# A change to a kernel

A Trainium2 kernel in Tile. Each change is traced through the code before it is run; then its result is given, and at the end why.

## The inputs

From the reference program:

~~~python
D_MODEL = 1024
BATCH = 1
SEQ = 1024
DEPTH = 1
DEC_BATCH = 8
DEC_SEQ = 4
PAST_LEN = 4096
PAGE_SIZE = 128
ATTN_WIDTH = D_MODEL // 2
HEAD_DIM = 64
N_HEADS = ATTN_WIDTH // HEAD_DIM
N_KV_HEADS = 2
GROUP = N_HEADS // N_KV_HEADS
KV_WIDTH = N_KV_HEADS * HEAD_DIM
WINDOW = 128
POOL_WIDTH = D_MODEL - ATTN_WIDTH
POOL_WINDOWS = (2, 4, 8, 16)
N_POOL_GROUPS = len(POOL_WINDOWS)
POOL_GROUP_WIDTH = POOL_WIDTH // N_POOL_GROUPS
POOL_STATE = max(POOL_WINDOWS) - 1
IN_WIDTH = ATTN_WIDTH + 2 * KV_WIDTH + POOL_WIDTH
MIX_WIDTH = ATTN_WIDTH + POOL_WIDTH
D_FF = ((8 * D_MODEL + 3 * 256 - 1) // (3 * 256)) * 256
PLE_DIM = 256
EPS = 1e-6
kernel_name = "hymba_pool_swa_sink_decoder_step"
_drawn_inputs = setup_inputs
def setup_inputs(seed: int = 0) -> dict:
    key = jax.random.key(seed)
    ks = jax.random.split(key, 24)
    f32 = jnp.float32
    def nrm(k, shape, scale):
        return jax.random.normal(k, shape, f32) * scale
    def gain(k, shape):
        return 1.0 + 0.1 * jax.random.normal(k, shape, f32)
    return {
        "x_prompt": nrm(ks[0], (BATCH, SEQ, D_MODEL), 1.0),
        "x_sample": nrm(ks[1], (DEC_BATCH, DEC_SEQ, D_MODEL), 1.0),
        "p_prompt": nrm(ks[2], (DEPTH, BATCH, SEQ, PLE_DIM), 1.0),
        "p_sample": nrm(ks[3], (DEPTH, DEC_BATCH, DEC_SEQ, PLE_DIM), 1.0),
        "cache_k": nrm(ks[4], (DEPTH, DEC_BATCH, WINDOW, N_KV_HEADS, HEAD_DIM), 1.0),
        "cache_v": nrm(ks[5], (DEPTH, DEC_BATCH, WINDOW, N_KV_HEADS, HEAD_DIM), 1.0),
        "state_pool": nrm(ks[6], (DEPTH, DEC_BATCH, POOL_STATE, POOL_WIDTH), 1.0),
        "norm_mix_pre": gain(ks[7], (DEPTH, D_MODEL)),
        "norm_mix_post": gain(ks[8], (DEPTH, D_MODEL)),
        "norm_ffn_pre": gain(ks[9], (DEPTH, D_MODEL)),
        "norm_ffn_post": gain(ks[10], (DEPTH, D_MODEL)),
        "w_in": nrm(ks[11], (DEPTH, D_MODEL, IN_WIDTH), D_MODEL ** -0.5),
        "w_out": nrm(ks[12], (DEPTH, MIX_WIDTH, D_MODEL), MIX_WIDTH ** -0.5),
        "attn_sinks": nrm(ks[13], (DEPTH, N_HEADS), 0.5),
        "w_pool": nrm(ks[14], (DEPTH, N_POOL_GROUPS, POOL_GROUP_WIDTH, POOL_GROUP_WIDTH), POOL_GROUP_WIDTH ** -0.5),
        "pool_scale": gain(ks[15], (DEPTH, POOL_WIDTH)),
        "w_gate": nrm(ks[16], (DEPTH, D_MODEL, D_FF), D_MODEL ** -0.5),
        "w_up": nrm(ks[17], (DEPTH, D_MODEL, D_FF), D_MODEL ** -0.5),
        "w_down": nrm(ks[18], (DEPTH, D_FF, D_MODEL), D_FF ** -0.5),
        "w_ple": nrm(ks[19], (DEPTH, PLE_DIM, D_MODEL), PLE_DIM ** -0.5),
        "w_ple_gate": nrm(ks[20], (DEPTH, D_MODEL, D_MODEL), D_MODEL ** -0.5),
    }
def setup_inputs(seed=0):
    import zlib
    import numpy as np
    out = dict(_drawn_inputs(seed))
    spreads = {}
    factors = {'attn_sinks': 8.0}
    for name, (base, spread) in spreads.items():
        noise = np.random.default_rng([zlib.crc32(name.encode()), seed]).standard_normal(out[name].shape)
        drawn = base * np.exp(spread * noise) if base else spread * noise
        out[name] = __import__('jax').numpy.asarray(drawn.astype(out[name].dtype))
    for name, factor in factors.items():
        out[name] = (out[name] * factor).astype(out[name].dtype)
    return out
~~~

## The kernel

This version passes the check below. Parts that the changes do not touch are left out, as marked.

~~~python
from contextlib import ExitStack
import numpy as np
import concourse.bass as bass
import concourse.tile as tile
from concourse import mybir
from concourse._compat import with_exitstack
from concourse.masks import make_identity
F32 = mybir.dt.float32
F32R = mybir.dt.float32r
AF = mybir.ActivationFunctionType
ALU = mybir.AluOpType
AX = mybir.AxisListType
P = 128
D = 1024
KC = D // P
SEQ = 1024
NDEC, DSEQ = 8, 4
T = SEQ + NDEC * DSEQ
G = 3
N = T // G
NS = (N,) * G
OFF = tuple(N * g for g in range(G + 1))
NX = N
TB = 3
WIN = 128
NB = SEQ // WIN
PW = (2, 4, 8, 16)
PST = 15
FFC = 22
SLAB = 4
NSLAB = FFC // SLAB
REST = FFC - SLAB * NSLAB
AHEAD = 3
LOOK = 4
PLE = 256
EPS = 1e-6
NEG = -1.0e30
UPRE = 16
UEXT = PST + DSEQ
ULEN = UPRE + SEQ + NDEC * UEXT
W_PAIRS = 4
W_RAW = 3
WARM = 8
A_SLOTS = 30
@with_exitstack
def trunk_kernel(
    ctx: ExitStack,
    tc: tile.TileContext,
    x,
    p,
    w_in,
    w_out_a,
    w_out_b,
    w_pool,
    w_gu,
    w_dn,
    w_dl,
    w_pg,
    w_ple,
    gains,
    pscale,
    sink_p,
    sink_d,
    masks,
    dmask,
    pfix,
    ck,
    cv,
    st,
    y_o,
    kp_o,
    vp_o,
    pp_o,
    ks_o,
    vs_o,
    vn_o,
    ps_o,
):
    nc = tc.nc
    te, ve, se, ge = nc.tensor, nc.vector, nc.scalar, nc.gpsimd
    cpool = ctx.enter_context(tc.tile_pool(name="cpool", bufs=1))
    wpool = ctx.enter_context(tc.tile_pool(name="wpool", bufs=1))
    apool = ctx.enter_context(tc.tile_pool(name="apool", bufs=1))
    spool = ctx.enter_context(tc.tile_pool(name="spool", bufs=2))
    psum = ctx.enter_context(tc.tile_pool(name="psum", bufs=8, space=bass.MemoryType.PSUM))
    dpool = ctx.enter_context(tc.tile_pool(name="dpool", bufs=1, space=bass.MemoryType.DRAM))
    cnt = [0]
    def nm(s):
        cnt[0] += 1
        return f"{s}{cnt[0]}"
    def act_tile(shape, dt=F32, s="a"):
        return apool.tile(shape, dt, tag="a", bufs=A_SLOTS, name=nm(s))
    def half(g, dt=F32, s="h"):
        return act_tile([P, 4, NS[g]], dt, s)
    pinned = [False]
    def mt(out, src):
        ins = te.transpose(out, src, ident)
        if pinned[0]:
            tc.keep_in_program_order(ins)
    def mm(*args, **kw):
        ins = te.matmul(*args, **kw)
        if pinned[0]:
            tc.keep_in_program_order(ins)
    def bank():
        return psum.tile([P, 512], F32, tag="b", name=nm("b"))
    def tmp(n, s="t", dt=F32):
        return spool.tile([P, n], dt, tag="tmp", bufs=6, name=nm(s), padded_shape=[P, NX])
    def const(shape, src=None, s="c", dt=F32):
        t = cpool.tile(shape, dt, name=nm(s))
        if src is not None:
            nc.scalar.dma_start(t, src)
        return t
    gn = const([P, 4, KC], gains)
    psc, skp, skd = const([P, 4]), const([P, 8]), const([P, 2])
    ident = const([P, P])
    make_identity(nc, ident)
    diag = const([P, TB, P])
    lap = TB * P - N
    for i in range(TB - 1):
        ge.tensor_copy(diag[:, i, :], ident)
    ge.memset(diag[:, TB - 1, :], 0.0)
    ge.tensor_copy(diag[:, TB - 1, : P - lap], ident[:, lap:])
    ones = const([P, P])
    ge.memset(ones, 1.0)
    ones_r = const([P, P], dt=F32R)
    ge.tensor_copy(ones_r, ones)
    epst = const([P, 1])
    ge.memset(epst, EPS)
    plan = []
    fixed = [False]
    def fix(ins):
        if fixed[0]:
            tc.keep_in_program_order(ins)
    def split(hi, lo, src):
        fix(se.copy(hi, src))
        fix(ve.tensor_tensor(lo, src, hi.bitcast(F32), op=ALU.subtract))
    raws, pairs = {}, {}
    def w_load(j):
        if j >= len(plan) or j in raws:
            return
        src, shape = plan[j]
        t = wpool.tile(shape, F32, tag="wr", bufs=W_RAW, name=nm("wr"))
        nc.sync.dma_start(t, src)
        raws[j] = t
    def w_tile(shape, s):
        return wpool.tile(shape, F32R, tag="wp", bufs=2 * W_PAIRS, name=nm(s))
    def w_split(j):
        if j >= len(plan) or j in pairs:
            return
        w_load(j)
        shape = plan[j][1]
        hi, lo = w_tile(shape, "wh"), w_tile(shape, "wl")
        split(hi, lo, raws[j])
        pairs[j] = (hi, lo)
    lazy = [False]
    def weights(j, ahead=W_PAIRS - 1):
        for i in range(j, j + (0 if lazy[0] else ahead) + 1):
            w_split(i)
            w_load(i + 1)
        return pairs[j]
    def add_plan(src, shape):
        plan.append((src, shape))
        return len(plan) - 1
    U0 = [add_plan(w_in[6 + c], [P, KC, P]) for c in range(4)]
    WK = add_plan(w_in[0], [P, KC, P])
    WV = add_plan(w_in[1], [P, KC, P])
    WQ = [add_plan(w_in[2 + c], [P, KC, P]) for c in range(4)]
    WOP = [add_plan(w_out_a[1, j], [P, 4, 256]) for j in range(2)]
    WOA, WO = [[], []], [[None] * 4, [None] * 4]
# ... lines 170 to 174 left out
    ITEMS = []
    def item(kind, *js):
        ITEMS.append((kind, js))
        return len(ITEMS) - 1
    def direct_item(src, shape=(P, KC, P)):
        return item("direct", add_plan(src, list(shape)))
    def half_item(src):
        return item("half", add_plan(src, [P, KC, P]))
    def small_item(src):
        return item("small", add_plan(src, [P, 2, 256]))
    def seven_items(a1, a2, small=None):
        jg = direct_item(a1)
        more = () if small is None else (small_item(small),)
        ju = half_item(a2)
        return (jg, ju, item("sums", jg, ju), *more)
    STEPS = []
    def step(kind, *args):
        STEPS.append((kind, args))
    def s_one(s, i):
        c = SLAB * s + i
        step("one", s, i, (direct_item(w_gu[c, 0]), direct_item(w_gu[c, 1])))
    def s_pair(s, i):
        c = SLAB * s + i
        step("pair", s, i, seven_items(w_gu[c, 0], w_gu[c, 1]))
    def s_dn_one(s, *ts):
        for t in ts:
            step("dn_one", s, t, direct_item(w_dn[s, t // 2, t % 2]))
    def s_dn_pair(s, j):
        step("dn_pair", s, j, seven_items(w_dn[s, j, 0], w_dn[s, j, 1]))
    def s_dn_rest(*gs):
        step("dn_rest", gs, [direct_item(w_dl[j], (P, REST, 512)) for j in range(2)])
# ... lines 206 to 211 left out
    for s in range(NSLAB):
        for i in range(SLAB):
            s_pair(s, i)
            if s == 0 and i < 2:
                s_dn_one(AHEAD - 1, 2 * i, 2 * i + 1)
                if i == 1:
                    step("spill_sums")
            if s and i in (1, 2):
                s_dn_pair(s - 1, i - 1)
    s_pair(NSLAB, 0)
# ... lines 222 to 240 left out
    LATE = (6, 7, *range(6))
    wp = STEPS[-1][1][1][3]
    for m in LATE:
        if m < 6 and m % 2 == 0:
            wp = small_item(w_ple[m // 2])
        step("ple_one", m, wp, direct_item(w_pg[m]))
    made = {}
    def two_in_one(shape):
        t = w_tile([P, 2, shape[1] * shape[2]], "w2")
        return tuple(t[:, h, :].rearrange("p (a b) -> p a b", a=shape[1]) for h in range(2))
    def need(k, ahead=LOOK):
        for i in range(len(made), min(k + ahead + 1, len(ITEMS))):
            kind, js = ITEMS[i]
            if kind == "direct":
                w_split(js[0])
                made[i] = pairs[js[0]]
            elif kind == "half":
                w_load(js[0])
                hl = two_in_one([P, 4, P])
                split(*hl, raws[js[0]][:, 4:8, :])
                made[i] = hl
            elif kind == "small":
                w_load(js[0])
                hl = two_in_one([P, 2, 256])
                split(*hl, raws[js[0]])
                made[i] = hl
            else:
                made[i] = w_sums(*(raws[ITEMS[j][1][0]] for j in js))
            for kind, js in ITEMS[i + 1 : i + 3]:
                if kind != "sums":
                    w_load(js[0])
        return made[k]
    def gemm(ps, ops, start=True, stop=True):
        last = len(ops) - 1
        for i, (wh, wl, xh, xl) in enumerate(ops):
            mm(ps, wh, xh, start=start and i == 0, stop=False)
            mm(ps, wh, xl, start=False, stop=False)
            mm(ps, wl, xh, start=False, stop=stop and i == last)
    def ops8(w, xs):
        wh, wl = w
        return [
            (wh[:, k, :], wl[:, k, :], xs[k // 4][0][:, k % 4, :], xs[k // 4][1][:, k % 4, :])
            for k in range(KC)
        ]
    def rstd_first(acc):
        n = acc.shape[1]
        sm = bank()
        for i in range(TB):
            at = min(i * P, n - P)
            mm(sm[:, i : i + 1], acc[:, at : at + P], ones[:, 0:1], start=True, stop=True)
        sd = spool.tile([P, TB], F32, tag="sd", name=nm("sd"))
        fix(se.activation(sd, sm[:, :TB], AF.Sqrt, bias=epst, scale=1.0 / D))
        fix(ve.reciprocal(sd, sd))
        hl = spool.tile([P, 2, TB], F32R, tag="hl", name=nm("hl"))
# ... lines 295 to 298 left out
        for h in range(2):
            dg = dg2[:, h]
            fix(
                ve.tensor_tensor(
                    dg, diag, hl[:, h].bitcast(F32).unsqueeze(2).to_broadcast([P, TB, P]), op=ALU.mult
                )
            )
            dgs.append(dg.rearrange("p i k -> p (i k)"))
        yield 6, 14
        ps = bank()
        for h in range(2):
            mm(ps[:, :n], ones_r, dgs[h][:, :n], start=h == 0, stop=h == 1)
        return ps[:, :n]
    def rstd_steps(acc, wait=14):
        w = acc.shape[1] // 4
        sm = bank()
        for j in range(4):
            mm(sm[32 * j : 32 * j + 32, :w], ones[:, :32], acc[:, j * w : (j + 1) * w], start=True, stop=True)
        t = act_tile([P, 2 * (TB * P + w)], F32R, "dg")
        dgs = [t[:, h * TB * P : h * TB * P + 4 * w] for h in range(2)]
        hl = t[:, 2 * TB * P :].rearrange("p (h k) -> p h k", h=2)
        sd = spool.tile([P, w], F32, tag="sw", name=nm("sw"))
        se.activation(sd, sm[:, :w], AF.Sqrt, bias=epst, scale=1.0 / D)
        ve.reciprocal(sd, sd)
        ve.tensor_copy(hl[:, 0], sd)
        ve.tensor_tensor(hl[:, 1], sd, hl[:, 0].bitcast(F32), op=ALU.subtract)
        lead = ident[:, ::32].unsqueeze(2).to_broadcast([P, 4, w])
        for h in range(2):
            part = hl[:, h].bitcast(F32).unsqueeze(1).to_broadcast([P, 4, w])
            ve.tensor_tensor(dgs[h].rearrange("p (i k) -> p i k", i=4), lead, part, op=ALU.mult)
        yield 6, wait
        ps = bank()
        for h in range(2):
            mm(ps[:, : 4 * w], ones_r, dgs[h], start=h == 0, stop=h == 1)
        return ps[:, : 4 * w]
    def acc_rows():
        t = act_tile([P, 4, NX], s="acc")
        return [t[:, g, : NS[g]] for g in range(G)]
    def sum_halves(sqs, acc, eng=ve):
        a, b = sqs
        fix(eng.tensor_tensor(a, a, b, op=ALU.add))
        fix(eng.tensor_tensor(a[:, 0:2, :], a[:, 0:2, :], a[:, 2:4, :], op=ALU.add))
        fix(eng.tensor_tensor(acc, a[:, 0, :], a[:, 1, :], op=ALU.add))
    def bc4(r):
        return r.unsqueeze(1).to_broadcast([P, 4, r.shape[1]])
    def load(dst, src):
        tc.keep_in_program_order(nc.sync.dma_start(dst, src))
    tc.keep_in_program_order(se.activation(const([P, 1]), epst, AF.Sqrt))
    warm = bank()
    for _ in range(WARM):
        te.matmul(warm[:, :P], ones, ones, start=True, stop=True)
    xr = {}
    def x_load(g, h, n=1):
        xr[g, h] = half(g, s="xr")
        for c in range(0, 4, 4 // n):
            cs = slice(c, c + 4 // n)
            k = slice(4 * h + c, 4 * h + c + 4 // n)
            load(xr[g, h][:, cs, :], x[:, k, OFF[g] : OFF[g + 1]])
    xs, acc1, r1 = [[None] * 2 for _ in range(G)], acc_rows(), [None] * G
    def x_operand(g, h):
        t = xr[g, h]
        hi, lo = half(g, F32R), half(g, F32R)
        for c in range(4):
            gc = gn[:, 0, 4 * h + c : 4 * h + c + 1]
            fix(se.activation(hi[:, c, :], t[:, c, :], AF.Identity, scale=gc))
            fix(
                ve.scalar_tensor_tensor(
                    lo[:, c, :], t[:, c, :], gc, hi[:, c, :].bitcast(F32), op0=ALU.mult, op1=ALU.subtract
                )
            )
        xs[g][h] = hi, lo
    def x_squares(g):
        for h in range(2):
            fix(se.activation(xr[g, h], xr[g, h], AF.Square))
    def x_sums(g):
        sum_halves([xr[g, h] for h in range(2)], acc1[g])
    def u_load(c, h):
        j = U0[c]
        if h == 0:
            shape = plan[j][1]
            raws[j] = act_tile(shape) if c == 3 else wpool.tile(shape, F32, tag="wr", bufs=W_RAW, name=nm("wr"))
        load(raws[j][:, 4 * h : 4 * h + 4, :], plan[j][0][:, 4 * h : 4 * h + 4, :])
    def u_split(c, h):
        j = U0[c]
        if h == 0:
            pairs[j] = w_tile(plan[j][1], "wh"), w_tile(plan[j][1], "wl")
        split(*(t[:, 4 * h : 4 * h + 4, :] for t in pairs[j]), raws[j][:, 4 * h : 4 * h + 4, :])
    u_load(0, 0)
    x_load(0, 0, 2)
    for c in range(1, 4):
        u_load(c, 0)
    x_load(0, 1)
    for c in range(2):
        u_load(c, 1)
    x_load(1, 0)
    for c in range(2, 4):
        u_load(c, 1)
    x_load(1, 1)
    fixed[0] = True
    u_split(0, 0)
    x_operand(0, 0)
    for c in range(1, 4):
        u_split(c, 0)
    x_operand(0, 1)
    for c in range(2):
        u_split(c, 1)
    x_load(2, 0)
    x_operand(1, 0)
    for c in range(2, 4):
        u_split(c, 1)
    x_squares(0)
    x_sums(0)
    x_operand(1, 1)
    x_squares(1)
    x_load(2, 1)
    for dst, src in ((psc, pscale), (skp, sink_p), (skd, sink_d)):
        load(dst, src)
    wpl = wpool.tile([P, 4, P], F32, tag="wr", bufs=W_RAW, name="wpl")
    nc.sync.dma_start(wpl, w_pool)
    mixp, mixa = [None] * G, [None] * G
    def mix_tiles(g):
        return half(g, F32R, "mh"), half(g, F32R, "ml")
    wpl2 = act_tile([P, 2, 4, P], F32R)
    wplh, wpll = wpl2[:, 0], wpl2[:, 1]
    sts = act_tile([P, 8 * NDEC * PST + 4 * 16 + 4 * PST])
    n = 4 * NDEC * PST
    stt, pso = (sts[:, i * n : (i + 1) * n].rearrange("p (c b t) -> p c b t", c=4, t=PST) for i in range(2))
    pfx = sts[:, 2 * n : 2 * n + 64].rearrange("p (c t) -> p c t", c=4)
    ppo = sts[:, 2 * n + 64 :].rearrange("p (c t) -> p c t", c=4)
    nc.scalar.dma_start(pfx, pfix)
    nc.sync.dma_start(stt, st)
    def toks(a, g):
        lo, hi = UPRE + OFF[g], UPRE + min(SEQ, OFF[g + 1])
        parts = [(a[:, lo:hi], slice(0, hi - lo))]
        if hi - lo < NS[g]:
            d = a[:, UPRE + SEQ : ULEN].rearrange("p (b t) -> p b t", t=UEXT)
            parts.append((d[:, :, PST:], slice(hi - lo, NS[g])))
        return parts
    def like(a, v):
        return a.rearrange("p (b t) -> p b t", t=DSEQ) if len(v.shape) == 3 else a
    us, ups = [], {}
    for c in range(4):
        ue = act_tile([P, ULEN])
        ge.memset(ue[:, 0:UPRE], 0.0)
        us.append(ue)
    def u_decode(c):
        return us[c][:, UPRE + SEQ : ULEN].rearrange("p (b t) -> p b t", t=UEXT)
    def u_prod(c, g, h):
        if h == 0:
            ups[c, g] = bank()
        ps = ups[c, g][:, : NS[g]]
        wh, wl = pairs[U0[c]]
        xh, xl = xs[g][h]
        for k in range(4):
            mm(ps, wh[:, 4 * h + k, :], xh[:, k, :], start=h == 0 and k == 0, stop=False)
            mm(ps, wh[:, 4 * h + k, :], xl[:, k, :], start=False, stop=False)
        for k in range(4):
            mm(ps, wl[:, 4 * h + k, :], xh[:, k, :], start=False, stop=h == 1 and k == 3)
    def u_evict(c, g):
        for v, cols in toks(us[c], g):
            fix(ve.tensor_tensor(v, like(ups[c, g][:, cols], v), like(r1[g][:, cols], v), op=ALU.mult))
    def u_norm(steps, g):
        try:
            next(steps)
        except StopIteration as e:
            fix(se.copy(acc1[g], e.value))
            r1[g] = acc1[g]
    pinned[0] = True
    norms = [None] * G
    norms[0] = rstd_first(acc1[0])
    for h in range(2):
        for c in range(4):
            u_prod(c, 0, h)
    u_prod(0, 1, 0)
    u_norm(norms[0], 0)
    x_sums(1)
    u_prod(1, 1, 0)
    x_operand(2, 0)
    u_norm(norms[0], 0)
    for c in range(4):
        u_evict(c, 0)
        if c >= 2:
            u_prod(c, 1, 0)
    fixed[0] = False
    x_operand(2, 1)
    for c in range(4):
        u_prod(c, 1, 1)
    norms[1] = rstd_steps(acc1[1])
    u_norm(norms[1], 1)
    for h in range(2):
        u_prod(0, 2, h)
    u_norm(norms[1], 1)
    x_squares(2)
    x_sums(2)
    for c in range(4):
        u_evict(c, 1)
        se.copy(u_decode(c)[:, :, 0:PST], stt[:, c])
    split(wplh, wpll, wpl)
    norms[2] = rstd_first(acc1[2])
    u_norm(norms[2], 2)
    for h in range(2):
        u_prod(1, 2, h)
    u_norm(norms[2], 2)
# ... lines 502 to 507 left out
    def u_pool(c):
        ue, dec = us[c], u_decode(c)
        ge.tensor_copy(ppo[:, c, :], ue[:, UPRE + SEQ - PST : UPRE + SEQ])
        ge.tensor_copy(pso[:, c], dec[:, :, DSEQ:UEXT])
        s = ue
        two = [act_tile([P, ULEN]) for _ in range(min(2, c + 1))]
        for sh in range(c + 1):
            k = 1 << sh
            s2 = two[sh % 2]
            lo = 2 * k - 1
            ge.tensor_tensor(s2[:, lo:ULEN], s[:, lo:ULEN], s[:, lo - k : ULEN - k], op=ALU.add)
            s = s2
        ge.tensor_tensor(s[:, UPRE : UPRE + 16], s[:, UPRE : UPRE + 16], pfx[:, c, :], op=ALU.mult)
        for g in range(G):
            if mixp[g] is None:
                mixp[g] = mix_tiles(g)
            hi, lo = mixp[g]
            for (sv, cols), (uv, _) in zip(toks(s, g), toks(ue, g)):
                ve.scalar_tensor_tensor(sv, sv, 1.0 / PW[c], uv, op0=ALU.mult, op1=ALU.subtract)
                split(like(hi[:, c, cols], sv), like(lo[:, c, cols], sv), sv)
    def u_mix(c):
        for g in range(G):
            ps = bank()
            hi, lo = mixp[g][0][:, c, :], mixp[g][1][:, c, :]
            gemm(ps[:, : NS[g]], [(wplh[:, c, :], wpll[:, c, :], hi, lo)])
            gc = psc[:, c : c + 1]
            se.activation(hi, ps[:, : NS[g]], AF.Identity, scale=gc)
            ve.scalar_tensor_tensor(lo, ps[:, : NS[g]], gc, hi.bitcast(F32), op0=ALU.mult, op1=ALU.subtract)
    qkv = []
    def project(i, j, g):
        ps = bank()
        gemm(ps[:, : NS[g]], ops8(weights(j), xs[g]))
        ve.tensor_tensor(qkv[i][:, OFF[g] : OFF[g + 1]], ps[:, : NS[g]], r1[g], op=ALU.mult)
    PROJ = [WK, WV, *WQ]
    for i, j in enumerate(PROJ):
        qkv.append(act_tile([P, T]))
        for g in range(G) if j != WQ[-1] else (2, 0):
            project(i, j, g)
        if i < 4:
# ... lines 547 to 554 left out
    for c in range(4):
        ge.tensor_copy(
            qd.rearrange("p (g c e) -> p g c e", g=4, c=4)[:, :, c, :],
            qT[c][:, SEQ:].rearrange("p (g e) -> p g e", g=4),
        )
    ys = [[half(g, s="y"), None] for g in range(G)]
    nc.scalar.dma_start(am, masks)
    nskp, nskd = const([P, 8]), const([P, 2])
    ge.tensor_scalar(nskp, skp, -1.0, None, op0=ALU.mult)
    ge.tensor_scalar(nskd, skd, -1.0, None, op0=ALU.mult)
    vtok, vmix = act_tile([P, NB, P]), act_tile([P, NB, P])
    def v_turned():
        for h in range(2):
            ps = bank()
            for i in range(4):
                b = 4 * h + i
                mt(ps[:, i * P : (i + 1) * P], vT[:, b * P : (b + 1) * P])
            v = ps.rearrange("p (b c) -> p b c", c=P)
            se.copy(vtok[:, 4 * h : 4 * h + 4, :], v)
            ge.tensor_copy(vmix[0:64, 4 * h : 4 * h + 4, :], vtok[0:64, 4 * h : 4 * h + 4, :])
        ge.tensor_copy(vmix[64:P, 1:NB, :], vtok[64:P, 0 : NB - 1, :])
        ps = bank()
        mt(ps[: NDEC * DSEQ, :P], vT[:, SEQ:])
        se.copy(vdec, ps[: NDEC * DSEQ, :P])
        nc.scalar.dma_start(kp_o, kT[:, SEQ - WIN : SEQ])
        nc.scalar.dma_start(vp_o, vtok[:, NB - 1, :])
    def put(o, lo_tok, n):
        v = o[:, : 4 * n].rearrange("p (c t) -> p c t", t=n)
        at = lo_tok
        while at < lo_tok + n:
            g = max(i for i in range(G) if OFF[i] <= at)
            m = min(lo_tok + n, OFF[g + 1]) - at
            if mixa[g] is None:
                mixa[g] = mix_tiles(g)
            hi, lo = mixa[g]
            src = v[:, :, at - lo_tok : at - lo_tok + m]
            dst = slice(at - OFF[g], at - OFF[g] + m)
            se.copy(hi[:, :, dst], src)
            ve.tensor_tensor(lo[:, :, dst], src, hi[:, :, dst].bitcast(F32), op=ALU.subtract)
            at += m
    def softmax(*parts):
        scale = 0.125
        held = []
        for t, nh, sk, nsk in parts:
            mx = spool.tile([P, nh], F32, tag="mx", name=nm("mx"))
            fix(ve.tensor_reduce(mx, t, axis=AX.X, op=ALU.max))
            nmx = spool.tile([P, nh], F32, tag="nmx", name=nm("nmx"))
            fix(ve.scalar_tensor_tensor(nmx, mx, -scale, nsk, op0=ALU.mult, op1=ALU.min))
            es = spool.tile([P, nh], F32, tag="es", name=nm("es"))
            fix(ve.tensor_tensor(es, sk, nmx, op=ALU.add))
            held.append((nmx, es))
        sums = []
        for (t, nh, _, _), (nmx, es) in zip(parts, held):
            se.activation(es, es, AF.Exp)
            sm = spool.tile([P, nh], F32, tag="sm", name=nm("sm"))
# ... lines 610 to 613 left out
            sums.append(sm)
        for (t, nh, _, _), (_, es), sm in zip(parts, held, sums):
            fix(ve.tensor_tensor(sm, sm, es, op=ALU.add))
            fix(ve.reciprocal(sm, sm))
            nk = t.shape[2]
            ge.tensor_tensor(t, t, sm.unsqueeze(2).to_broadcast([P, nh, nk]), op=ALU.mult)
    def m4(i):
        return am[:, i, :].unsqueeze(1).to_broadcast([P, 4, WIN])
    def v4(a):
        return a.rearrange("p (c k) -> p c k", k=WIN)
    def scores(b, now_=True):
        t = act_tile([P, 8, WIN])
        nk = 2 * WIN if b else WIN
        lo = b * WIN + WIN - nk
        at = WIN * 4 // nk
        both = [[bank() for _ in range(4 // at)] for _ in range(2)]
        for c in range(4):
            for kv in range(2):
                rows = slice(64 * kv, 64 * kv + 64)
                i = c % at
                mm(
                    both[kv][c // at][:, i * nk : (i + 1) * nk],
                    qT[c][rows, b * WIN : (b + 1) * WIN],
# ... lines 637 to 640 left out
        for kv in range(2):
            tk = t[:, 4 * kv : 4 * kv + 4, :]
            for i, ps in enumerate(both[kv]):
                tc_ = tk[:, i * at : (i + 1) * at, :]
                v = ps.rearrange("p (c k) -> p c k", k=nk)
                if b:
                    m = am[:, 0, :].unsqueeze(1).to_broadcast([P, at, WIN])
                    se.copy(tc_, v[:, :, :WIN])
                    ve.copy_predicated(tc_, m.bitcast(mybir.dt.int32), v[:, :, WIN:])
                else:
                    ve.tensor_tensor(tc_, v, m4(1), op=ALU.add)
        if now_:
            weigh(t)
        return t
    def weigh(t):
        for kv in range(2):
            hs = slice(4 * kv, 4 * kv + 4)
            softmax((t[:, hs, :], 4, skp[:, hs], nskp[:, hs]))
    def turned(b, t):
        ptc = act_tile([P, 8, WIN])
        ptp = act_tile([P, 8, WIN]) if b else None
        for kv in range(2):
            ps = bank()
            hs = slice(4 * kv, 4 * kv + 4)
            for c in range(4):
                mt(ps[:, c * P : (c + 1) * P], t[:, 4 * kv + c, :])
            fix(ve.tensor_tensor(ptc[:, hs, :], v4(ps), m4(2), op=ALU.mult))
            if b:
                fix(ve.tensor_tensor(ptp[:, hs, :], v4(ps), m4(3), op=ALU.mult))
        return ptc, ptp
    def values(b, parts):
        ptc, ptp = parts
        sides = [(kv, slice(64 * kv, 64 * kv + 64), slice(4 * kv, 4 * kv + 4)) for kv in range(2)]
        if not b:
            o = bank()
            for kv, cols, hs in sides:
                mm(o[cols, :], vtok[:, b, cols], ptc[:, hs, :], start=True, stop=True)
            put(o, 0, WIN)
            return
        q = [slice(0, 64), slice(64, P)]
        os_ = [bank() for _ in range(2)]
        for i, v in enumerate((vmix, vtok)):
            for kv, cols, hs in sides:
                mm(os_[i][cols, :256], v[:, b, cols], ptc[:, hs, q[i]], start=True, stop=False)
        for i in range(2):
            for kv, cols, hs in sides:
                mm(os_[i][cols, :256], vtok[q[i], b - 1, cols], ptp[q[i], hs, q[i]], start=False, stop=True)
        for i in range(2):
            put(os_[i], b * WIN + 64 * i, 64)
    ckt = act_tile([P, NDEC, WIN])
    cvt = act_tile([P, NDEC, P])
    NK = 2 * WIN + NDEC * DSEQ
    dmt = act_tile([P, NK])
    nc.sync.dma_start(ckt, ck)
    nc.sync.dma_start(cvt, cv)
    nc.sync.dma_start(dmt, dmask)
    def dscores():
        t = act_tile([P, 2, NK])
        both = [bank() for _ in range(2)]
        sides = [(slice(64 * kv, 64 * kv + 64), ps) for kv, ps in enumerate(both)]
        for g in range(4):
            gs = slice(32 * g, 32 * g + 32)
            for rows, ps in sides:
                k = ckt[rows, 2 * g : 2 * g + 2, :].rearrange("p b w -> p (b w)")
                mm(ps[gs, : 2 * WIN], qd[rows, gs], k, start=True, stop=True)
        for rows, ps in sides:
            mm(ps[:, 2 * WIN : NK], qd[rows], kT[rows, SEQ:], start=True, stop=True)
        for kv, ps in enumerate(both):
            ve.tensor_tensor(t[:, kv, :], ps[:, :NK], dmt, op=ALU.add)
        softmax((t, 2, skd, nskd))
        return t
    def dturned(t):
        pt = act_tile([P, 6, P])
        n = NDEC * DSEQ
        ps, pn = bank(), bank()
        for i in range(4):
            mt(ps[:, i * P : (i + 1) * P], t[:, i // 2, i % 2 * P : (i % 2 + 1) * P])
        for kv in range(2):
            mt(pn[:n, kv * P : (kv + 1) * P], t[:, kv, 2 * WIN :])
        se.copy(pt[:, 0:4, :], ps.rearrange("p (b c) -> p b c", c=P))
        se.copy(pt[:n, 4:6, :], pn[:n, : 2 * P].rearrange("p (b c) -> p b c", c=P))
        return pt
# ... lines 723 to 725 left out
        for kv, cols in enumerate(sides):
# ... lines 727 to 743 left out
    def out_pool(m, g):
        wh, wl = weights(WOP[m // 2], 1)
        cols = slice((m % 2) * P, (m % 2 + 1) * P)
        ps = bank()
        hi, lo = mixp[g]
        gemm(ps[:, : NS[g]], [(wh[:, k, cols], wl[:, k, cols], hi[:, k, :], lo[:, k, :]) for k in range(4)])
        se.copy(ys[g][0][:, m, :], ps[:, : NS[g]])
    acc = acc_rows()
    def squares_into(acc_g, src, first, eng=ve):
        if first:
            se.activation(acc_g, src, AF.Square)
        else:
            sq = tmp(src.shape[-1], "sq")
            se.activation(sq, src, AF.Square)
            eng.tensor_tensor(acc_g, acc_g, sq, op=ALU.add)
    def out_attn(m, g):
        wh, wl = weights(WOA[g != 2][m // 2], 1)
        cols = slice((m % 2) * P, (m % 2 + 1) * P)
        ps = bank()
        hi, lo = mixa[g]
        gemm(ps[:, : NS[g]], [(wh[:, k, cols], wl[:, k, cols], hi[:, k, :], lo[:, k, :]) for k in range(4)])
        yv = ys[g][0][:, m, :]
        ve.tensor_tensor(yv, yv, ps[:, : NS[g]], op=ALU.add)
        squares_into(acc[g], yv, m == 0)
        se.activation(yv, yv, AF.Identity, scale=gn[:, 1, m : m + 1])
    def out_proj(m, g):
        w = weights(WO[g != 2][m], int(g == 2 and m < KC - 1))
        ps = bank()
        if ys[g][1] is None:
            ys[g][1] = half(g, s="y")
        gemm(ps[:, : NS[g]], ops8(w, [mixa[g], mixp[g]]))
        se.activation(ys[g][1][:, m - 4, :], ps[:, : NS[g]], AF.Identity, scale=gn[:, 1, m : m + 1])
        squares_into(acc[g], ps[:, : NS[g]], False)
# ... lines 777 to 781 left out
    def filler(n):
        for _ in range(n):
            if fill:
                f, *at = fill.pop(0)
                f(*at)
# ... lines 787 to 826 left out
    x1d = [[dpool.tile([P, 4, NS[g]], F32, name=nm("x1d")) for _ in range(2)] for g in range(G)]
# ... lines 828 to 830 left out
    share = [0.6]
    def turn(n):
        now[0] += n
        for ch in [ch for ch in chains if ch[2]] or list(chains):
            while ch in chains and ch[1] <= now[0]:
                try:
                    load, wait = next(ch[0])
                except StopIteration:
                    chains.remove(ch)
                    break
                dve[0] = max(dve[0], now[0]) + load / share[0]
                ch[1] = dve[0] + wait
    def chain(steps, wait=0, alone=False):
        chains.append([steps, now[0] + wait, alone])
    def finish(ch_list):
        for ch in ch_list:
            for _ in ch[0]:
                pass
            chains.remove(ch)
    def ffn_steps(g):
        r = yield from rstd_steps(acc[g])
        for yh, xh in zip(ys[g], x1[g]):
# ... lines 853 to 883 left out
    def flat(t):
        return t[0][0], t[0][1], t[1][0], t[1][1]
    def f_operand(src, g):
        hi, lo = half(g, F32R, "fh"), half(g, F32R, "fl")
        split(hi, lo, src)
        return hi, lo
    f7 = {}
    fsd = [dpool.tile([P, 4, N], F32, name=nm("fsd")) for _ in range(2)]
    def t_sum(name, b7, c0, c1, to):
        (b11, b21), (b12, b22) = c0, c1
        o11, o21, o12, o22 = to
        out, a, b = {
            "T1": (o11, b12, b11),
            "T3": (o12, b22, b12),
            "T2": (o22, b22, o11),
            "T4": (o21, b21, o22),
        }[name]
        ve.tensor_tensor(out, a, b, op=ALU.subtract)
        b7[name] = f_operand(out, 0)
    pinned[0] = True
# ... lines 904 to 921 left out
    def w_sums(a1, a2):
        a11, a12, a21, a22 = a1[:, 0:4, :], a1[:, 4:8, :], a2[:, 0:4, :], a2[:, 4:8, :]
        two = []
        for src, steps in (
            (a2, ((a21, a11, a21, ALU.subtract), (a22, a22, a21, ALU.subtract))),
            (a1, ((a11, a11, a22, ALU.add), (a12, a12, a22, ALU.subtract))),
        ):
            for out, a, b, op in steps:
                ge.tensor_tensor(out, a, b, op=op)
            hl = w_tile([P, KC, P], "sh"), w_tile([P, KC, P], "sl")
            split(*hl, src)
# ... lines 933 to 935 left out
    def ops4(w, x):
        return [(w[0][:, k, :], w[1][:, k, :], x[0][:, k, :], x[1][:, k, :]) for k in range(4)]
    def quarter(w, h):
        return tuple(t[:, 4 * h : 4 * h + 4, :] for t in w)
    def product(w, x):
        ps = bank()
        gemm(ps[:, :N], ops4(w, x))
        turn(12)
        return ps[:, :N]
    def direct(w, xs2):
        ps = bank()
        gemm(ps[:, :N], ops8(w, xs2))
        turn(24)
        return ps[:, :N]
    def add(out, a, ps):
        ve.tensor_tensor(out, a, ps, op=ALU.add)
    def seven(items, x7, done):
        ig, iu, is_ = items[:3]
# ... lines 954 to 956 left out
        c11 = tmp(N, "c11")
        add(c11, p1, product(quarter(wg, 1), x7["B21"]))
        done("C11", c11)
        p4 = product(need(iu), x7["T4"])
        s = need(is_)
        add(p1, p1, product(s["S2"], x7["T2"]))
        u3 = tmp(N, "u3")
        add(u3, p1, product(s["S3"], x7["T3"]))
        c21 = tmp(N, "c21")
        add(c21, u3, p4)
        done("C21", c21)
        p5 = product(s["S1"], x7["T1"])
        add(u3, u3, p5)
        add(p1, p1, p5)
        done("C22", u3)
        add(p1, p1, product(s["S4"], x7["B22"]))
        done("C12", p1)
    hid = {}
# ... lines 975 to 977 left out
    def hid_put(g, s, i, ht):
        if (g, s) not in hid:
            if s < NSLAB:
                hid[g, s] = half(g, F32R, "hid"), half(g, F32R, "hid")
            else:
                t = half(g, F32R, "hid")
                hid[g, s] = t[:, :REST, :], t[:, REST : 2 * REST, :]
        hi, lo = hid[g, s]
        split(hi[:, i, :], lo[:, i, :], ht)
    def h_operand(name, src):
        t = act_tile([P, 2, 2, N], F32R, "hp")
        split(t[:, 0], t[:, 1], src)
        h7[name] = t[:, 0], t[:, 1]
    def h_sum(name, out, a, b):
        ve.tensor_tensor(out, a, b, op=ALU.subtract)
        h_operand(name, out)
# ... lines 994 to 1006 left out
    def do_pair(s, i, items):
        t = {}
        def done(which, c):
            t[which] = c
            if which in ("C11", "C12"):
                se.activation(c, c, AF.Silu)
            if which == "C21" and i == 0:
                finish(list(chains))
                for g in (0, 1) if s < NSLAB else ():
                    hidf[g] = half(g, s="hf")
            for g, a, b in ((0, "C21", "C11"), (1, "C22", "C12")):
                if which == ("C21", "C12")[g]:
                    if s < NSLAB:
                        ve.tensor_tensor(hidf[g][:, i, :], t[a], t[b], op=ALU.mult)
                    else:
                        ve.tensor_tensor(t[a], t[a], t[b], op=ALU.mult)
                        hid_put(g, s, i, t[a])
        seven(items, f7, done)
        if s < NSLAB and i == SLAB - 1:
            chain(h_operands(), 6)
    def do_one(s, i, items):
        if (s, i) == (AHEAD, 0):
            do_reload_sums()
        sl = tmp(N, "sl")
        se.activation(sl, direct(need(items[0]), fs[2]), AF.Silu)
        ve.tensor_tensor(sl, sl, direct(need(items[1]), fs[2]), op=ALU.mult)
        hid_put(2, s, i, sl)
    def o_add(g, m, ps):
        if os_[g] is None:
            os_[g] = [half(g, s="o") for h in range(2)]
        o = os_[g][m // 4][:, m % 4, :]
        if (g, m) not in begun:
            begun.add((g, m))
            se.copy(o, ps)
        else:
            ve.tensor_tensor(o, o, ps, op=ALU.add)
        return o
    begun = set()
    def do_dn_one(s, t, it):
        wh, wl = need(it)
        hi, lo = hid[2, s]
        for r in range(2):
            ps = bank()
            gemm(ps[:, :N], [(wh[:, 2 * c + r, :], wl[:, 2 * c + r, :], hi[:, c, :], lo[:, c, :]) for c in range(SLAB)])
            turn(12)
            o_add(2, 4 * (t % 2) + 2 * (t // 2) + r, ps[:, :N])
    accp = {}
    def do_dn_pair(s, j, items):
        ia, ib, is_ = items
        for at, which, h, x in (
            (1, ia, 0, "B11"),
            (2, ia, 1, "B21"),
            (4, ib, None, "T4"),
            (6, is_, "S2", "T2"),
            (7, is_, "S3", "T3"),
            (5, is_, "S1", "T1"),
            (3, is_, "S4", "B22"),
        ):
            w = need(which)
            w = w if h is None else w[h] if which == is_ else quarter(w, h)
            xh, xl = h7[x]
            if at not in accp:
                accp[at] = half(0, s="ap")
            for r in range(2):
                ps = bank()
                gemm(ps[:, :N], [(w[0][:, 2 * c + r, :], w[1][:, 2 * c + r, :], xh[:, c, :], xl[:, c, :]) for c in range(2)])
                turn(6)
                o = accp[at][:, 2 * j + r, :]
                if s:
                    ve.tensor_tensor(o, o, ps[:, :N], op=ALU.add)
                else:
                    se.copy(o, ps[:, :N])
    def do_combine():
        finish(list(chains))
        fixed[0] = False
        for a, b in ((2, 1), (1, 6), (7, 1), (1, 5), (1, 3), (4, 7), (7, 5)):
            ve.tensor_tensor(accp[a], accp[a], accp[b], op=ALU.add)
        os_[0] = [accp[2], accp[4]]
        os_[1] = [accp[1], accp[7]]
        for g in (0, 1):
            begun.update((g, m) for m in range(KC))
    osd = [dpool.tile([P, 4, N], F32, name=nm("osd")) for _ in range(2)]
    def do_spill():
        finish(list(chains))
        share[0] = 0.9
    def do_spill_sums():
        for d, t in zip(osd, os_[2]):
            nc.sync.dma_start(d, t)
    def do_reload():
        fixed[0] = True
        def steps():
            ts = [half(2, s="fr") for h in range(2)]
            for h in range(2):
                nc.sync.dma_start(ts[h], fsd[h])
            yield 0, 75
            for h in range(2):
                fs[2][h] = f_operand(ts[h], 2)
                yield 10, 12
        chain(steps())
    def do_reload_sums():
        os_[2] = [half(2, s="o") for _ in range(2)]
        for d, t in zip(osd, os_[2]):
            nc.sync.dma_start(t, d)
    x2 = [[None] * 2 for _ in range(G)]
    x2s = [None] * G
    x27 = {}
    pls = [None] * G
    x2d = [[dpool.tile([P, 4, NS[g]], F32, name=nm("x2d")) for _ in range(2)] for g in range(2)]
    acc3 = []
    def do_dn_rest(gs, its):
        if not acc3:
            acc3.extend(acc_rows())
        for g in gs:
            hi, lo = hid[g, NSLAB]
            for m in range(KC):
                wh, wl = need(its[m // 4], 1)
                cols = slice((m % 4) * P, (m % 4 + 1) * P)
                ps = bank()
                gemm(ps[:, :N], [(wh[:, c, cols], wl[:, c, cols], hi[:, c, :], lo[:, c, :]) for c in range(REST)])
                turn(6)
                squares_into(acc3[g], o_add(g, m, ps[:, :N]), m == 0)
        if 2 in gs:
            chain(one_steps(), 40)
        else:
            share[0] = 0.5
            chain(pair_steps(), 19)
    def x2_steps(g, operand):
        for h in range(2):
            x2[g][h] = half(g, s="x2")
            nc.sync.dma_start(x2[g][h], x1d[g][h])
        r = yield from rstd_steps(acc3[g], 22)
        for h in range(2):
            yh, xh = os_[g][h], x2[g][h]
            ve.tensor_tensor(yh, yh, bc4(r), op=ALU.mult)
            for c in range(4):
                k = 4 * h + c
                ve.scalar_tensor_tensor(
                    xh[:, c, :], yh[:, c, :], gn[:, 3, k : k + 1], xh[:, c, :], op0=ALU.mult, op1=ALU.add
                )
                if c % 2:
                    yield 12, 0
            operand(g, h, xh)
            yield 10, 0
    def pl_load(g):
        pl = half(g, F32R, "pl")
        pls[g] = pl[:, 0:2, :], pl[:, 2:4, :]
        raw = act_tile([P, 2, NS[g]])
        nc.sync.dma_start(raw, p[:, :, OFF[g] : OFF[g + 1]])
        return raw
    def pair_operand(g, h, xh):
        nc.sync.dma_start(x2d[g][h], xh)
        if (g, h) != (1, 0):
            x27[f"B{h + 1}{g + 1}"] = f_operand(xh, g)
    def pair_steps():
        raws = [pl_load(g) for g in (0, 1)]
        for g in (0, 1):
            yield from x2_steps(g, pair_operand)
            split(*pls[g], raws[g])
        for name in ("T1", "T2", "T4", "T3"):
            t_sum(name, x27, x2[0], x2[1], flat(os_))
            yield 15, 10
    def one_steps():
        x2s[2] = []
        yield from x2_steps(2, lambda g, h, xh: x2s[2].append(f_operand(xh, g)))
        raw = pl_load(2)
        split(*pls[2], raw)
        yield 6, 0
    def embed(wp, xm, m, g, sg):
        wh, wl = need(wp)
        ph, pl = pls[g]
        cols = slice((m % 2) * P, (m % 2 + 1) * P)
        pp = bank()
        gemm(pp[:, :N], [(wh[:, k, cols], wl[:, k, cols], ph[:, k, :], pl[:, k, :]) for k in range(2)])
        turn(6)
        ve.tensor_tensor(sg, sg, pp[:, :N], op=ALU.mult)
        yo = tmp(N, "yo")
        ve.tensor_tensor(yo, sg, xm, op=ALU.add)
        nc.sync.dma_start(y_o[:, m, OFF[g] : OFF[g + 1]], yo)
    xm = [None] * 2
    def do_ple_pair(i, items):
        if i % 2 == 0:
            for g in (0, 1):
                xm[g] = half(g, s="xm")
                nc.sync.dma_start(xm[g], x2d[g][i // 2])
        def done(which, c):
            r, g = (int(a) - 1 for a in which[1:])
            m = 2 * i + r
            se.activation(c, c, AF.Sigmoid)
            embed(items[3], xm[g][:, m % 4, :], m, g, c)
        seven(items, x27, done)
    def do_ple_one(m, wp, w):
        if m == LATE[0]:
            finish(list(chains))
        sg = tmp(N, "sg")
        se.activation(sg, direct(need(w), x2s[2]), AF.Sigmoid)
        embed(wp, x2[2][m // 4][:, m % 4, :], m, 2, sg)
    do = {
        "one": do_one,
        "pair": do_pair,
        "dn_one": do_dn_one,
        "dn_pair": do_dn_pair,
        "dn_rest": do_dn_rest,
        "combine": do_combine,
        "spill": do_spill,
        "spill_sums": do_spill_sums,
        "reload": do_reload,
        "ple_pair": do_ple_pair,
        "ple_one": do_ple_one,
    }
    for kind, args in STEPS:
        if kind == "ple_pair" and args[0] == 0:
            finish(list(chains))
            share[0] = 0.5
        do[kind](*args)
_OUTS = [
    ("y", (P, KC, T)),
    ("kp", (P, WIN)),
    ("vp", (P, P)),
    ("pp", (P, 4, PST)),
    ("ks", (P, NDEC, WIN)),
    ("vs", (WIN - DSEQ, NDEC, P)),
    ("vn", (NDEC * DSEQ, P)),
    ("ps", (P, 4, NDEC, PST)),
]
def _layout(i):
    f = lambda a: np.asarray(a, dtype=np.float32) if not isinstance(a, np.ndarray) else a
    i = {k: f(v) for k, v in i.items()}
    tok = lambda a, s, c: np.concatenate([a.reshape(-1, c), s.reshape(-1, c)]).reshape(T, c // P, P).transpose(2, 1, 0)
# ... lines 1235 to 1238 left out
    tiles = lambda w: w.reshape(w.shape[0] // P, P, w.shape[1] // P, P).transpose(2, 1, 0, 3)
# ... lines 1240 to 1251 left out
    out = {
# ... lines 1253 to 1266 left out
        "sink_d": np.tile(np.repeat(sinks.reshape(2, 4).T, 8, axis=0), (4, 1)),
# ... lines 1268 to 1275 left out
def kernel(**inputs):
    import concourse.bacc as _bacc
    from concourse.bass_utils import run_bass_kernel_spmd as _run
    nc = _bacc.Bacc("TRN2", target_bir_lowering=False, num_devices=1, dynamic_dma_scratch_size=1024)
    arrays, args = {}, []
    for name, a in _layout(inputs).items():
        arrays[f"in_{name}_dram"] = a
        args.append(nc.dram_tensor(f"in_{name}_dram", a.shape, mybir.dt.from_np(a.dtype), kind="ExternalInput").ap())
    for name, shape in _OUTS:
        args.append(nc.dram_tensor(f"out_{name}_dram", shape, F32, kind="ExternalOutput").ap())
# ... lines 1286 to 1291 left out
    return (
# ... lines 1293 to 1295 left out
        kv(o["vp"]),
        o["pp"].transpose(2, 1, 0).reshape(1, 1, PST, 512),
        kv(o["ks"].transpose(1, 2, 0)),
        kv(np.concatenate([o["vs"].transpose(1, 0, 2), o["vn"].reshape(NDEC, DSEQ, P)], 1)),
# ... lines 1300 to 1302 left out
~~~

## The check

Each version is built for the chip and then run in the instruction-level simulator with its race detector on. The run must end, and the outputs must be finite and agree with the reference within bounds. A version can fail by a data race, a semaphore race, a deadlock, NaN or inf, wrong values, a read of memory that it has not written, or a refusal by the build. The simulator fills memory that was never written with NaN and refuses most reads of bytes that still belong to an earlier tile. Tile gives a tile its slot at its first write; tiles of one tag take their slots in the order in which the code first writes them, while other ready work may be reordered; a deadlock over slots is found when the kernel is built.

## Change 1, to the kernel above

~~~diff
--- before.py
+++ after.py
@@ -94,9 +94,11 @@
         return act_tile([P, 4, NS[g]], dt, s)
     pinned = [False]
     def mt(out, src):
-        ins = te.transpose(out, src, ident)
-        if pinned[0]:
-            tc.keep_in_program_order(ins)
+        for h in range(2):
+            r = slice(64 * h, 64 * h + 64)
+            ins = te.transpose(out[:, r], src[r], ident[r, r])
+            if pinned[0]:
+                tc.keep_in_program_order(ins)
     def mm(*args, **kw):
         ins = te.matmul(*args, **kw)
         if pinned[0]:
~~~

### Trace

1. The diff has one hunk, in `mt`. The single `te.transpose(out, src, ident)` becomes two transposes, `te.transpose(out[:, r], src[r], ident[r, r])`, with r = 0:64 and then r = 64:128. It touches TensorE only, the PSUM tiles of tag "b" given as `out`, the SBUF sources `vT` and `t`, and `ident`. No tile, tag or pool size is added. The printed callers are `v_turned` (two places), `turned` and `dturned` (two places).

2. Are shapes and indices right at each caller?
- `v_turned`, `mt(ps[:, i * P : (i + 1) * P], vT[:, b * P : (b + 1) * P])`. For outer h=0, i=0 (b=0), the first half reads `vT[0:64, 0:128]` and writes `ps[0:128, 0:64]`; the second reads `vT[64:128, 0:128]` and writes `ps[0:128, 64:128]`. For i=2 the columns are 256:320 and 320:384. On the last trip, b=7, i=3, the source is `vT[:, 896:1024]` and the columns are 384:448 and 448:512.
- `mt(ps[: NDEC * DSEQ, :P], vT[:, SEQ:])`: source halves [64, 32], outputs `ps[0:32, 0:64]` and `ps[0:32, 64:128]`.
- `turned`: source `t[:, 4 * kv + c, :]` is [128, 128], with the same column pattern for c=0..3.
- `dturned`: `NK` = 256 + 32 = 288, so `t[:, kv, 2 * WIN :]` is [128, 32]; outputs are `pn[0:32, 128*kv : 128*kv+64]` and the next 64 columns.
Output column j of a transpose is source partition j, so the halves cover the same 128 columns with the same values. The arithmetic is unchanged.

3. Are the operands legal and written? `ident[64:128, 64:128]` is a 64×64 identity, written by `make_identity(nc, ident)` before any use. It starts at partition 64, as does `src[64:128]`, so both operands name row position 64. The output starts at partition 0. All are fp32, and the PSUM offset of 64 columns is 256 bytes, aligned to the element. The Trainium skill (TensorE: Matmul & The Clock Gate) allows tile positions at 0, 32, 64 and 96 when they match the start partitions, and treats a transpose as a matmul in transpose mode. No operand rule is broken by the printed slices.

4. Do the written-bits spoil a half? The second half may clear the bits of the whole bank over its quadrants, but bits are cleared and data stays. Nothing accumulates onto these tiles: the readers are `se.copy(vtok[...], v)`, `se.copy(vdec, ...)`, `ve.tensor_tensor(ptc[:, hs, :], v4(ps), m4(2), ...)`, `ve.tensor_tensor(ptp[:, hs, :], v4(ps), m4(3), ...)` and `se.copy(pt[...], ...)`. Values survive.

5. What are the neighbours on TensorE? Before the change every transpose contracted over 128 partitions, one row tile filling the array. Now the h=0 instruction uses array rows 0–63 and the h=1 instruction rows 64–127. They are two row tiles of one 64-row tiling mode. `bank()` returns `psum.tile([P, 512], F32)`, 2048 bytes per partition, exactly one bank. Both halves write into that one tile, on the same partitions: quadrants 0–3 for the 128-wide cases, quadrant 0 for the 32-token cases. Only the columns differ.

6. Does anything keep the two writes apart? The Trainium skill (PSUM — Partial Sum Buffer) states that different row tiles must not access one bank at the same time, that software has to synchronise them, and that two TensorE writes from different row tiles into one bank and quadrant were measured to raise the collision error. Disjoint columns do not help. On this engine matmuls start and end in program order, yet those on different row groups run concurrently, a few nanoseconds apart. Tile gives two TensorE instructions queue order only, and `tc.keep_in_program_order(ins)` adds issue order, not a completion wait. No semaphore or reader stands between h=0 and h=1. The pair conflicts on every call.

7. Does the kernel elsewhere respect this rule? In `scores`, `both[kv]` gives each `rows = slice(64 * kv, ...)` its own bank; `dscores` does likewise with `both`. In `values`, `os_[i]` pairs `q[i]` with its own bank, and the writes sharing a bank there alternate between full 128-row and 64-row matmuls or differ in column tile. The new `mt` has no such separation.

8. Remaining places: PSUM use stays at 8 slots of tag "b", first written in the same order, so no slot cycle arises. Readers still wait on both writers through tile tracking. The lines that call `v_turned`, `turned` and `dturned`, and part of `dvalues`, are left out, so which call comes first is not shown.

9. Weighing: shapes, values and slots close in steps 2–4 and 8. A build refusal of the sliced transpose has no support in the printed lines. The conflict of step 6 is structural and present at the first `mt` call on any schedule. The forecast is a PSUM bank conflict between two row tiles, reported as a data race.

Verdict before the run: it fails with a data race (chance of passing: 17 in 100).

### Result

The version failed with a data race.

~~~text
PsumBankConflict: PSUM bank conflict (core 0): PE WRITE(b163_1302) and the earlier PE WRITE(b163_1302) both use PSUM bank 7, partitions 0-31, and nothing orders them: the earlier instruction is PE instruction #757 and engine PE is only synchronized with PE instructions through #651. PSUM collision: two Tensor Engine matmuls from different row tiles (stationary operands at SBUF partitions 0 and 64, tiling mode 64x128) write the same PSUM bank quadrant (partitions 0-127 and 0-127) without ordering. The PE array runs different row tiles of one tiling mode concurrently; on trn2 this is NRT error 1004 (PSUM_COLLISION) at 4 or more fp32 columns per matmul and silently wrong sums at 1-2 columns.
Prior Instruction I-1303 :  PE Matmult wait:S[DVE_49]>=135 out=[dt.float32@b163_1302_set:[[512, 128], [1, 64]]] in=[dt.float32@c5_77_set:[[128, 64], [1, 64]], dt.float32@a99_747_set:[[1056, 64], [1, 128]]] start_tensor_calc=True stop_tensor_calc=True is_transpose=True tile_size=(64, 128) tile_position=(0, 0) 
Current Instruction I-1304 :  PE Matmult out=[dt.float32@b163_1302_set+64:[[512, 128], [1, 64]]] in=[dt.float32@c5_77_set+8256:[[128, 64], [1, 64]], dt.float32@a99_747_set+67584:[[1056, 64], [1, 128]]] start_tensor_calc=True stop_tensor_calc=True is_transpose=True tile_size=(64, 128) tile_position=(64, 0) 
~~~

## Why change 1 failed

Another version passed the same check. Against the failing version (the hunks that bear on the fault; 7 others are left out):

~~~diff
--- before.py
+++ after.py
@@ -94,11 +94,9 @@
         return act_tile([P, 4, NS[g]], dt, s)
     pinned = [False]
     def mt(out, src):
-        for h in range(2):
-            r = slice(64 * h, 64 * h + 64)
-            ins = te.transpose(out[:, r], src[r], ident[r, r])
-            if pinned[0]:
-                tc.keep_in_program_order(ins)
+        ins = te.transpose(out, src, ident)
+        if pinned[0]:
+            tc.keep_in_program_order(ins)
     def mm(*args, **kw):
         ins = te.matmul(*args, **kw)
         if pinned[0]:
~~~

The change splits `te.transpose(out, src, ident)` into two transposes over `src[r]` with `ident[r, r]`, r = 0:64 and 64:128. I-1303 runs at `tile_position=(0, 0)` and I-1304 at `(64, 0)`, both with `tile_size=(64, 128)`. They write columns 0–63 and 64–127 of one tile, `b163_1302`, in bank 7, on partitions 0–127. The source row of 1056 elements is `T`, and the offsets agree: 67584 = 64 × 1056 and 8256 = 64 × 128 + 64. This is likely the first trip of `v_turned`, reading `vT[:, 0:128]`.

The deciding rule comes from the message and from the Trainium skill (PSUM — Partial Sum Buffer), which agree: two row tiles of one tiling mode run concurrently and must not write one bank quadrant unordered, even at disjoint columns. I-1304 carries no wait; PE is synchronized only through #651, and the earlier write is #757.

The repair restores the single `te.transpose(out, src, ident)`, one row tile of 128 rows, which cures the fault because the pair no longer exists. A chip would likely be harmed: the skill measured error 1004 from 4 fp32 columns per matmul, and these write 64 (not run on a chip).

The trace in hindsight. Step 6 decided it: both halves of `mt` write one `bank()` tile from rows 0–63 and 64–127 with queue order only, as I-1303 and I-1304 show. The result settles the doubt of steps 3 and 9: the build accepted the sliced transposes. It largely settles step 8, which rested on left-out lines: the first call met is likely `v_turned` with b=0. The values argued in steps 2 and 4 were not checked, since the run stopped at the race (not run). Step 7 rested partly on the left-out lines of `scores`.

To carry over. When a change splits a matmul or PE transpose along the partitions of its SBUF operands, check whether the pieces become different row tiles writing the same PSUM bank and quadrant. Disjoint columns and program order on TensorE do not keep row tiles of one tiling mode apart.
